# A change to a kernel

A Trainium2 kernel in Tile. Each change is traced through the code before it is run; then its result is given, and at the end why.

## The inputs

From the reference program:

~~~python
D_MODEL = 2048
BATCH = 1
SEQ = 1024
DEPTH = 1
CHUNK = 64
EPS = 1e-6
D_A = D_MODEL // 2
A_HEADS = 8
A_DK = D_A // A_HEADS
A_DV = D_A // A_HEADS
D_B = D_MODEL // 2
CONV_W = 3
N_BRANCH = 2
IN_SIZES = (D_A, D_A, D_A, D_A, D_B, D_B, D_B, D_B)
IN_COLS = sum(IN_SIZES)
kernel_name = "hgrn2_shortconv_gated_hybrid"
_drawn_inputs = setup_inputs
def setup_inputs(seed: int = 0) -> dict:
    key = jax.random.key(seed)
    ks = jax.random.split(key, 16)
    f32 = jnp.float32
    nrm = lambda k, shape, scale: (jax.random.normal(k, shape, f32) * scale)
    return {
        "x": nrm(ks[0], (BATCH, SEQ, D_MODEL), 1.0),
        "c": nrm(ks[1], (BATCH, D_MODEL), 1.0),
        "w_ada": nrm(ks[2], (DEPTH, D_MODEL, 3 * D_MODEL), D_MODEL ** -0.5),
        "b_ada": nrm(ks[3], (DEPTH, 3 * D_MODEL), 0.02),
        "g_pre": 1.0 + nrm(ks[4], (DEPTH, D_MODEL), 0.02),
        "w_in": nrm(ks[5], (DEPTH, D_MODEL, IN_COLS), D_MODEL ** -0.5),
        "lb_logits": nrm(ks[6], (DEPTH + 1, D_A), 0.1),
        "g_head_a": 1.0 + nrm(ks[7], (DEPTH, A_DV), 0.02),
        "conv_w": nrm(ks[8], (DEPTH, CONV_W, D_B), CONV_W ** -0.5),
        "conv_b": nrm(ks[9], (DEPTH, D_B), 0.02),
        "w_up_a": nrm(ks[10], (DEPTH, D_A, D_MODEL), D_A ** -0.5),
        "w_up_b": nrm(ks[11], (DEPTH, D_B, D_MODEL), D_B ** -0.5),
        "w_merge": nrm(ks[12], (DEPTH, D_MODEL, N_BRANCH * D_MODEL), D_MODEL ** -0.5),
        "b_merge": nrm(ks[13], (DEPTH, N_BRANCH * D_MODEL), 0.02),
        "w_o": nrm(ks[14], (DEPTH, D_MODEL, D_MODEL), D_MODEL ** -0.5),
        "g_post": 1.0 + nrm(ks[15], (DEPTH, D_MODEL), 0.02),
    }
def setup_inputs(seed=0):
    import zlib
    import numpy as np
    out = dict(_drawn_inputs(seed))
    spreads = {}
    factors = {'g_pre': 3.018,
     'lb_logits': 3.998,
     'g_head_a': 64.0,
     'conv_b': 37.842,
     'b_merge': 8.0,
     'g_post': 14.766}
    for name, (base, spread) in spreads.items():
        noise = np.random.default_rng([zlib.crc32(name.encode()), seed]).standard_normal(out[name].shape)
        drawn = base * np.exp(spread * noise) if base else spread * noise
        out[name] = __import__('jax').numpy.asarray(drawn.astype(out[name].dtype))
    for name, factor in factors.items():
        out[name] = (out[name] * factor).astype(out[name].dtype)
    return out
~~~

## The kernel

This version passes the check below. Parts that the changes do not touch are left out, as marked.

~~~python
from contextlib import ExitStack
import concourse.bass as bass
import concourse.tile as tile
from concourse import mybir
from concourse.masks import make_identity
from concourse._compat import with_exitstack
F32 = mybir.dt.float32
F32R = mybir.dt.float32r
U8 = mybir.dt.uint8
AF = mybir.ActivationFunctionType
ALU = mybir.AluOpType
AX = mybir.AxisListType
P = 128
S = 1024
D = 2048
KT = D // P
HS = 512
NH = 8
CH = 64
EPS = 1e-6
@with_exitstack
def tile_hgrn2_shortconv_block(
# ... lines 23 to 26 left out
):
# ... lines 28 to 30 left out
    out = out[0]
    w_ada_v = w_ada[0].rearrange("(k p) (t e) -> p k t e", p=P, t=3)
    halves_v = lambda w: w[0].rearrange("(g two p) e -> p two g e", p=P, two=2)
    w_in_v, w_merge_v = halves_v(w_in), halves_v(w_merge)
    w_up_a_v, w_up_b_v = halves_v(w_up_a), halves_v(w_up_b)
    w_o_v = w_o[0].rearrange("(g two p) (q c e) -> p two g q c e", p=P, two=2, q=2, c=2)
    const = ctx.enter_context(tc.tile_pool(name="const", bufs=1))
    wp = ctx.enter_context(tc.tile_pool(name="wp", bufs=2))
    big = ctx.enter_context(tc.tile_pool(name="big", bufs=38, side="right"))
    dram = ctx.enter_context(tc.tile_pool(name="dram", bufs=1, space=bass.MemoryType.DRAM))
    psum = ctx.enter_context(tc.tile_pool(name="psum", bufs=4, space=bass.MemoryType.PSUM))
    NU = 48
    u_scr = [dram.tile([P, 3, HS], F32, name=f"u_scr{i}") for i in range(NU)]
    s_scr = [dram.tile([P, 2, S], F32, name=f"s_scr{i}") for i in range(NU)]
    hb_scr = [[dram.tile([P, S], F32, name=f"hb_scr{p}_{g}") for g in range(8)] for p in range(3)]
    y_scr = [dram.tile([P, S], F32, name=f"y_scr{i}") for i in range(16)]
    g_scr = [dram.tile([P, S], F32, name=f"g_scr{i}") for i in range(32)]
    pb_scr = [dram.tile([P, S], F32, name=f"pb_scr{i}") for i in range(16)]
    m_scr = [dram.tile([P, S], F32, name=f"m_scr{i}") for i in range(16)]
    t_scr = [[dram.tile([P, S], F32, name=f"t{n}_scr{i}") for i in range(8)] for n in range(4)]
    gg_scr = dram.tile([P, D], F32, name="gg_scr")
    def ps(tag, name):
        return psum.tile([P, HS], F32, tag=tag, name=name)
    def bigt(dt, name):
        return big.tile([P, S], dt, tag="big", name=name)
    def pair(name):
        return big.tile([P, 2, HS], F32R, tag="big", name=name)
    const.tile([P, 32], F32, name="pad")
    ident = const.tile([P, P], F32, name="ident")
    make_identity(nc, ident)
    rows_c = const.tile([16, P], F32, name="rows_c")
    nc.scalar.dma_start(out=rows_c, in_=c[0].rearrange("(n p) -> n p", p=P))
    rows_a = const.tile([80, P], F32, name="rows_a")
    rows_b = const.tile([49, P], F32, name="rows_b")
# ... lines 65 to 72 left out
    eps_t = const.tile([P, 1], F32, name="eps_t")
    nc.vector.memset(eps_t, EPS)
    ones = const.tile([P, P], F32, name="ones")
    nc.vector.memset(ones, 1.0)
    pc = ps("aux", "pc")
    nc.tensor.transpose(out=pc[:, 0:16], in_=rows_c, identity=ident[0:16, 0:16])
    c_act = const.tile([P, 16], F32, name="c_act")
    nc.scalar.activation(out=c_act, in_=pc[:, 0:16], func=AF.Exp, scale=-1.0)
    nc.vector.tensor_scalar(out=c_act, in0=c_act, scalar1=1.0, scalar2=None, op0=add)
    nc.vector.reciprocal(out=c_act, in_=c_act)
    nc.vector.tensor_mul(out=c_act, in0=pc[:, 0:16], in1=c_act)
    cols = const.tile([P, 80 + 49], F32, name="cols")
    nc.tensor.transpose(out=pc[:, 16:96], in_=rows_a, identity=ident[0:80, 0:80])
    nc.tensor.transpose(out=pc[:, 96:145], in_=rows_b, identity=ident[0:49, 0:49])
    nc.vector.tensor_copy(out=cols, in_=pc[:, 16:145])
    gpre_c = cols[:, 0:16]
    bshift_c = cols[:, 16:32]
    bscale_c = cols[:, 32:48]
    bm_c = cols[:, 48:80]
    cw_c = cols[:, 80:104]
    cb_c = cols[:, 104:112]
    gh_c = cols[:, 128:129]
    ones_r = const.tile([P, P], F32R, name="ones_r")
    nc.vector.tensor_copy(out=ones_r, in_=ones)
    ss = const.tile([P, 8, 2], F32, name="ss")
    rr = const.tile([P, 8], F32, name="rr")
    lo_h, hi_h = slice(0, HS), slice(HS, S)
    halves = [lo_h, hi_h]
    def mm3(o, ah, al, bh, bl, first, last, pin=False):
        mm = nc.tensor.matmul(o, ah, bh, start=first, stop=False, skip_group_check=True)
        if pin:
            tc.keep_in_program_order(mm)
        nc.tensor.matmul(o, ah, bl, start=False, stop=False, skip_group_check=True)
        nc.tensor.matmul(o, al, bh, start=False, stop=last, skip_group_check=True)
    def split_w(raw, shape=(8, P), out_t=None):
        if out_t is None:
            out_t = [wp.tile([P, *shape], F32R, tag=t, name=t) for t in ("w_hi", "w_lo")]
        hi, lo = out_t
        nc.scalar.copy(out=hi, in_=raw)
        nc.vector.tensor_sub(out=lo, in0=raw, in1=hi.bitcast(F32))
        return hi, lo
    def split_h(t, raw, eng):
        eng(out=t[:, 0], in_=raw)
        nc.vector.tensor_sub(out=t[:, 1], in0=raw, in1=t[:, 0].bitcast(F32))
    STAGES = ("p1", "p6", "p2", "p7", "p5", "p4", "p3")
    def factor(stage, he, ho, tmp):
        b11, b12, b21, b22 = he[:, lo_h], he[:, hi_h], ho[:, lo_h], ho[:, hi_h]
        v = nc.vector
        if stage == "p1":
            return b11
        if stage == "p6":
            v.tensor_sub(out=b11, in0=b12, in1=b11)
            t = tmp()
            v.tensor_sub(out=t, in0=b22, in1=b11)
            v.tensor_sub(out=b12, in0=b22, in1=b12)
            return t
        if stage == "p2":
            return b21
        if stage == "p7":
            return b12
        if stage == "p5":
            return b11
        if stage == "p4":
            t = tmp()
            v.tensor_sub(out=t, in0=b22, in1=b11)
            v.tensor_sub(out=b21, in0=t, in1=b21)
            return b21
        return b22
    def product(o, w, f, more=False, pin=False, gs=None):
        n = len(f)
        for g in gs or range(n):
            mm3(o, w[0][:, g], w[1][:, g], f[g][:, 0], f[g][:, 1], g == 0 and not more, g == n - 1, pin)
    ph_pool = tc.tile_pool(name="ph0", bufs=2)
    ph = ph_pool.__enter__()
    xrow = [[None] * 2 for _ in range(8)]
    xT = [None] * KT
    def load_x(si):
        for q in range(2):
            t = bigt(F32, f"x_{si}_{q}")
            nc.sync.dma_start(out=t, in_=x[si * P:(si + 1) * P, q * S:(q + 1) * S])
            xrow[si][q] = t
    def norm_x(si):
        for q in range(2):
            xq = xrow[si][q]
            junk = wp.tile([P, S], F32, tag="raw", name="junk", bufs=5)
            if q:
                nc.scalar.activation(out=junk, in_=xq, func=AF.Square, accum_out=ss[:, si, q:q + 1])
            else:
                nc.vector.scalar_tensor_tensor(out=junk, in0=xq, scalar=1.0, in1=xq, op0=mult, op1=mult, accum_out=ss[:, si, q:q + 1])
        rs = rr[:, si:si + 1]
        nc.vector.tensor_add(out=rs, in0=ss[:, si, 0:1], in1=ss[:, si, 1:2])
        nc.scalar.activation(out=rs, in_=rs, func=AF.Sqrt, scale=1.0 / D, bias=eps_t)
        nc.vector.reciprocal(out=rs, in_=rs)
        if si % 2:
            nc.vector.tensor_scalar(out=xrow[si][1], in0=xrow[si][1], scalar1=rs, scalar2=None, op0=mult)
        else:
            nc.scalar.activation(out=xrow[si][1], in_=xrow[si][1], func=AF.Copy, scale=rs)
        nc.gpsimd.tensor_scalar(out=xrow[si][0], in0=xrow[si][0], scalar1=rs, scalar2=0.0, op0=mult, op1=add)
    def transpose_x(hf):
        for k in range(KT):
            p = ps("mm", "px")
            for st in range(4):
                nc.tensor.transpose(out=p[:, st * P:(st + 1) * P],
                                    in_=xrow[hf * 4 + st][k // 8][:, (k % 8) * P:(k % 8 + 1) * P], identity=ident)
            if hf == 0:
                xT[k] = bigt(F32, f"xT_{k}")
            if k % 2:
                nc.vector.tensor_copy(out=xT[k][:, halves[hf]], in_=p)
            else:
                nc.scalar.copy(out=xT[k][:, halves[hf]], in_=p)
    a_c = const.tile([P, 16], F32, name="a_c")
    sh_c = const.tile([P, 16], F32, name="sh_c")
    n_ada = [0]
    def ada_load(t, q, k):
        n_ada[0] += 1
        if n_ada[0] % 3:
            raw = bigt(F32, "ada_raw").rearrange("p (k e) -> p k e", k=2)
        else:
            raw = ph.tile([P, 2, HS], F32, tag="ada", name="ada_raw", bufs=4)
        nc.sync.dma_start(out=raw, in_=w_ada_v[:, k:k + 2, t, q * HS:(q + 1) * HS])
        return raw
    def ada_pair(q):
        prow = ps("aux", "prow")
        row_p, row_v = (ph.tile([P, HS], F32, tag=t, name=t) for t in ("row_p", "row_v"))
        for k in range(0, KT, 2):
            sr, hr = ada_load(1, q, k), ada_load(0, q, k)
            for j in (k, k + 1):
                sc = c_act[:, j:j + 1]
                nc.tensor.matmul(prow[0:1, :], sc, sr[:, j - k, :], start=(j == 0), stop=(j == KT - 1))
                if j == 0:
                    nc.vector.tensor_scalar(out=row_v, in0=hr[:, 0, :], scalar1=sc, scalar2=None, op0=mult)
                else:
                    nc.vector.scalar_tensor_tensor(out=row_v, in0=hr[:, j - k, :], scalar=sc, in1=row_v, op0=mult, op1=add)
        nc.scalar.copy(out=row_p[0:1, :], in_=prow[0:1, :])
        pa = ps("aux", "pa")
        for n_p, row, c0 in ((1, row_p, 0), (P, row_v, 4)):
            for b in range(4):
                nc.tensor.matmul(pa[:, c0 + b:c0 + b + 1], row[0:n_p, b * P:(b + 1) * P], ones[0:n_p, 0:1],
                                 start=(b == 0 and c0 == 0), stop=(b == 3), skip_group_check=True)
        k4 = slice(4 * q, 4 * q + 4)
        nc.vector.tensor_add(out=a_c[:, k4], in0=pa[:, 0:4], in1=bscale_c[:, k4])
        nc.vector.scalar_tensor_tensor(out=a_c[:, k4], in0=a_c[:, k4], scalar=1.0, in1=gpre_c[:, k4], op0=add, op1=mult)
        nc.vector.tensor_add(out=sh_c[:, k4], in0=pa[:, 4:8], in1=bshift_c[:, k4])
    fa = {s: [None] * 8 for s in STAGES}
    keep = [None] * 4
    def factors_a(gs, vec=()):
        parts = []
        for g in gs:
            ke, ko = 2 * g, 2 * g + 1
            he, ho = xT[ke], xT[ko]
            if g % 2 == 0:
                keep[g // 2] = big.tile([P, 2, HS], F32, tag="big", name=f"keep{g // 2}")
            b11, b12, b21, b22 = he[:, lo_h], he[:, hi_h], ho[:, lo_h], keep[g // 2][:, g % 2]
            for o, i, k in ((he, he, ke), (b22, ho[:, hi_h], ko), (b21, b21, ko)):
                if g in vec:
                    nc.vector.tensor_scalar(out=o, in0=i, scalar1=a_c[:, k:k + 1], scalar2=sh_c[:, k:k + 1], op0=mult, op1=add)
                else:
                    nc.scalar.activation(out=o, in_=i, func=AF.Identity, scale=a_c[:, k:k + 1], bias=sh_c[:, k:k + 1])
            parts.append((g, b11, b12, b21, b22))
        def keep_f(s, g, raw):
            fa[s][g] = pair(f"f{s}_{g}")
            split_h(fa[s][g], raw, nc.scalar.copy)
        for g, b11, b12, b21, b22 in parts:
            keep_f("p1", g, b11)
        for g, b11, b12, b21, b22 in parts:
            nc.vector.tensor_sub(out=b12, in0=b22, in1=b12)
            nc.vector.tensor_add(out=b11, in0=b12, in1=b11)
            keep_f("p6", g, b11)
        for g, b11, b12, b21, b22 in parts:
            keep_f("p2", g, b21)
        for g, b11, b12, b21, b22 in parts:
            keep_f("p7", g, b12)
    def factors_b(g):
        xx = big.tile([P, 2, HS], F32, tag="big", name="xx")
        t2, b21 = fa["p6"][g].bitcast(F32), fa["p2"][g].bitcast(F32)
        b22 = keep[g // 2][:, g % 2]
        v = nc.vector
        v.tensor_add(out=xx[:, 0], in0=t2[:, 0], in1=t2[:, 1])
        v.tensor_add(out=xx[:, 1], in0=b21[:, 0], in1=b21[:, 1])
        v.tensor_sub(out=xx[:, 1], in0=xx[:, 0], in1=xx[:, 1])
        v.tensor_sub(out=xx[:, 0], in0=b22, in1=xx[:, 0])
        for n, raw in enumerate((xx[:, 0], xx[:, 1], b22)):
            t = pair(f"fb{n}_{g}")
            split_h(t, raw, nc.scalar.copy)
            nc.gpsimd.dma_start(out=hb_scr[n][g], in_=t.rearrange("p a b -> p (a b)").bitcast(F32))
    for si in range(8):
        load_x(si)
    for si in range(4):
        norm_x(si)
    transpose_x(0)
    for si in range(4, 8):
        norm_x(si)
    transpose_x(1)
    ada_pair(0)
    for q in range(1, 4):
        ada_pair(q)
        factors_a((2 * q - 2, 2 * q - 1))
    factors_a((6, 7), vec=(7,))
    ph_pool.__exit__(None, None, None)
    ph_pool = tc.tile_pool(name="ph1", bufs=1, reuse_waits="tile")
    ph = ph_pool.__enter__()
    units = [(w_in_v, (2 * j) * 1024 + i * P, (2 * j + 1) * 1024 + i * P) for i in range(NH) for j in range(4)]
    units += [(w_merge_v, 256 * m, 256 * m + P) for m in range(16)]
    def load_q(view, par, e0):
        raw = wp.tile([P, 8, P], F32, tag="raw", name="w_raw", bufs=5)
        nc.sync.dma_start(out=raw, in_=view[:, par, :, e0:e0 + P])
        return raw
    def unit_a(u):
        view, e1, e2 = units[u]
        a11, a21 = load_q(view, 0, e1), load_q(view, 0, e2)
        a22, a12 = load_q(view, 1, e2), load_q(view, 1, e1)
        o = ph.tile([P, 3, HS], F32, tag="o", name="o", bufs=2)
        s1, s2, s4 = (ph.tile([P, 8, P], F32, tag=f"s{n}", name=f"s{n}") for n in (1, 2, 4))
        px, py = ps("mm", "px"), ps("mm", "py")
        w1 = split_w(a11)
        if u:
            product(px, w1, fa["p1"])
        nc.vector.tensor_add(out=s1, in0=a21, in1=a22)
        nc.vector.tensor_sub(out=s2, in0=s1, in1=a11)
        nc.gpsimd.dma_start(out=s_scr[u][:, 0], in_=s1.rearrange("p a b -> p (a b)"))
        w6 = split_w(s2)
        if u == 0:
            for gs in (range(6), (6, 7)):
                product(px, w1, fa["p1"], pin=True, gs=gs)
                product(py, w6, fa["p6"], pin=True, gs=gs)
        nc.scalar.copy(out=o[:, 2], in_=px)
        if u:
            product(py, w6, fa["p6"])
        nc.vector.tensor_add(out=o[:, 1], in0=o[:, 2], in1=py)
        nc.vector.tensor_sub(out=s4, in0=a12, in1=s2)
        nc.gpsimd.dma_start(out=s_scr[u][:, 1], in_=s4.rearrange("p a b -> p (a b)"))
        product(px, split_w(a12), fa["p2"], more=True)
        nc.scalar.copy(out=o[:, 0], in_=px)
        nc.vector.tensor_sub(out=a21, in0=a11, in1=a21)
        product(py, split_w(a21), fa["p7"], more=True)
        nc.vector.tensor_add(out=o[:, 2], in0=o[:, 2], in1=py)
        nc.gpsimd.dma_start(out=u_scr[u], in_=o)
    gacc = [None]
    def gate_step(n):
        eb, kq = n // 8, n % 8
        raw = bigt(F32, "ga_raw").rearrange("p (k e) -> p k e", k=2)
        nc.sync.dma_start(out=raw, in_=w_ada_v[:, 2 * kq:2 * kq + 2, 2, eb * HS:(eb + 1) * HS])
        if kq == 0:
            gacc[0] = bigt(F32, "gacc")
        acc = gacc[0][:, lo_h]
        for j in range(2):
            k = 2 * kq + j
            if k == 0:
                nc.vector.tensor_scalar(out=acc, in0=raw[:, 0, :], scalar1=c_act[:, 0:1], scalar2=None, op0=mult)
            else:
                nc.vector.scalar_tensor_tensor(out=acc, in0=raw[:, j, :], scalar=c_act[:, k:k + 1], in1=acc, op0=mult, op1=add)
        if kq == 7:
            pg = ps("aux", "pg")
            nc.tensor.matmul(pg, ones, acc, start=True, stop=True)
            bg = bigt(F32, "bg")
            e0 = eb * HS
            nc.gpsimd.dma_start(out=bg[:, lo_h], in_=b_ada[:, 2 * D + e0:2 * D + e0 + HS].to_broadcast([P, HS]))
            nc.gpsimd.dma_start(out=bg[:, hi_h], in_=g_post[:, e0:e0 + HS].to_broadcast([P, HS]))
            gg = gacc[0][:, hi_h]
            nc.vector.tensor_add(out=gg, in0=pg, in1=bg[:, lo_h])
            nc.vector.tensor_mul(out=gg, in0=gg, in1=bg[:, hi_h])
            nc.gpsimd.dma_start(out=gg_scr[:, e0:e0 + HS], in_=gg)
    def sums_o(g):
        b11, b12, b21, b22 = (bigt(F32, "wo").rearrange("p (a b) -> p a b", a=2) for _ in range(4))
        for t, par, c in ((b12, 0, 1), (b22, 1, 1), (b11, 0, 0), (b21, 1, 0)):
            nc.sync.dma_start(out=t, in_=w_o_v[:, par, g, :, c, :])
        v = nc.vector
        v.tensor_sub(out=b22, in0=b22, in1=b12)
        v.tensor_sub(out=b12, in0=b12, in1=b11)
        v.tensor_add(out=b11, in0=b22, in1=b11)
        v.tensor_sub(out=b21, in0=b11, in1=b21)
        for n, t in enumerate((b12, b11, b22, b21)):
            nc.gpsimd.dma_start(out=t_scr[n][g], in_=t.rearrange("p a b -> p (a b)"))
    for u in range(NU):
        unit_a(u)
        if u < 16:
            if u % 2 == 0:
                factors_b(u // 2)
        elif u < 32:
            gate_step(2 * u - 32)
            gate_step(2 * u - 31)
        elif u % 2 == 0:
            sums_o((u - 32) // 2)
    ph_pool.__exit__(None, None, None)
    ph_pool = tc.tile_pool(name="ph2", bufs=1, reuse_waits="tile")
    ph = ph_pool.__enter__()
    fb = {s: [None] * 8 for s in ("p5", "p4", "p3")}
    for n, s in enumerate(("p5", "p4", "p3")):
        for g in range(8):
            fb[s][g] = pair(f"f{s}_{g}")
            nc.gpsimd.dma_start(out=fb[s][g].rearrange("p a b -> p (a b)").bitcast(F32), in_=hb_scr[n][g])
    third = (ph.tile([P, 8, P], F32R, name="hi3"), big.tile([P, 8, P], F32R, tag="big", name="lo3"))
    n_b = [0]
    def split_b(raw):
        n_b[0] += 1
        return split_w(raw, out_t=third if n_b[0] % 3 == 0 else None)
    def load_b(u):
        view, e1, e2 = units[u]
        s1, s4 = (wp.tile([P, 8, P], F32, tag="raw", name="s_raw", bufs=5) for _ in range(2))
        nc.sync.dma_start(out=s1.rearrange("p a b -> p (a b)"), in_=s_scr[u][:, 0])
        a22 = load_q(view, 1, e2)
        d1, d2 = bigt(F32, "d1"), bigt(F32, "d2")
        nc.sync.dma_start(out=d2[:, lo_h], in_=u_scr[u][:, 2])
        nc.sync.dma_start(out=s4.rearrange("p a b -> p (a b)"), in_=s_scr[u][:, 1])
        nc.sync.dma_start(out=d1.rearrange("p (a b) -> p a b", a=2), in_=u_scr[u][:, 0:2])
        return {"p5": s1, "p4": a22, "p3": s4, "d": (d1, d2)}
    scan_m = ph.tile([P, HS], F32, name="scan_m")
    nc.vector.memset(scan_m, 1.0)
    nc.vector.memset(scan_m.rearrange("p (c t) -> p c t", t=CH)[:, :, 0:1], 0.0)
    cmask_f = ph.tile([P, P], F32, name="cmask_f")
    nc.gpsimd.memset(cmask_f, 1.0)
    nc.gpsimd.affine_select(
        out=cmask_f, in_=cmask_f, pattern=[[1, P]], compare_op=ALU.is_ge,
        fill=0.0, base=0, channel_multiplier=-1,
    )
    nc.gpsimd.memset(cmask_f[0:CH, CH:P], 0.0)
    cmask = ph.tile([P, 4, P], U8, name="cmask")
    for j in range(4):
        nc.vector.tensor_copy(out=cmask[:, j, :], in_=cmask_f)
    sc_buf = [ph.tile([P, 4, P], F32, name=f"sc_buf{i}") for i in range(2)]
    for t in sc_buf:
        nc.gpsimd.memset(t, 0.0)
    lbt = const.tile([P, 6, 8], F32, name="lbt")
    noml = const.tile([P, 8], F32, name="noml")
# ... lines 397 to 405 left out
    nc.vector.tensor_scalar(out=lbt[:, 5, :], in0=lbt[:, 4, :], scalar1=-1.0, scalar2=1.0, op0=mult, op1=add)
    nc.vector.tensor_scalar(out=noml, in0=lbt[:, 5, :], scalar1=-1.0, scalar2=None, op0=mult)
    slots = {}
    def wide(tag):
        if tag not in slots:
            slots[tag] = bigt(F32, tag)
        return slots[tag]
    for tag in ("lf", "b", "e1", "e2", "e3", "vn", "zs"):
        wide(tag)
    def small(name, dt=F32):
        return ph.tile([P, HS], dt, tag="m", name=name, bufs=5)
    class Head:
        def __init__(self, hd):
            self.hd = hd
        def f(self, sig):
            hd = self.hd
            nc.scalar.activation(out=sig, in_=sig, func=AF.Sigmoid)
            lf, b, e1, e2, e3 = wide("lf"), wide("b"), wide("e1"), wide("e2"), wide("e3")
            dec = ph.tile([P, S // CH, 1], F32, tag="dec", name="dec")
            nc.scalar.activation(out=lf, in_=sig, func=AF.Ln, scale=oml_c[:, hd:hd + 1], bias=lb_c[:, hd:hd + 1])
            nc.vector.tensor_scalar(out=sig, in0=sig, scalar1=noml[:, hd:hd + 1], scalar2=oml_c[:, hd:hd + 1], op0=mult, op1=add)
            for hs in halves:
                nc.vector.tensor_tensor_scan(out=b[:, hs], data0=scan_m, data1=lf[:, hs], initial=0.0, op0=mult, op1=add)
            self.dec, self.sig = dec, sig
            self.e1, self.e2, self.e3, self.eb = e1, e2, e3, b
        def f2(self):
            e1, e2, e3, b = self.e1, self.e2, self.e3, self.eb
            b3, e23, e33 = (t.rearrange("p (c t) -> p c t", t=CH) for t in (b, e2, e3))
            nch = S // CH
            nc.vector.tensor_sub(out=e33, in0=b3[:, :, CH - 1:CH].to_broadcast([P, nch, CH]), in1=b3)
            nc.vector.tensor_sub(out=e23, in0=b3, in1=b3[:, :, CH // 2 - 1:CH // 2].to_broadcast([P, nch, CH]))
            nc.scalar.activation(out=e3, in_=e3, func=AF.Exp)
            nc.scalar.activation(out=e1, in_=e2, func=AF.Exp)
            nc.scalar.activation(out=e2, in_=e2, func=AF.Exp, scale=-1.0)
            nc.scalar.activation(out=b, in_=b, func=AF.Exp)
        def f3(self):
            e2, e3, sig, dec = self.e2, self.e3, self.sig, self.dec
            b3 = self.eb.rearrange("p (c t) -> p c t", t=CH)
            nc.vector.tensor_mul(out=e3, in0=e3, in1=sig)
            nc.vector.tensor_mul(out=e2, in0=e2, in1=sig)
            nc.gpsimd.tensor_copy(out=dec, in_=b3[:, :, CH - 1:CH])
            d2 = dec.rearrange("p (b two) x -> p b two x", two=2)
            decp = ph.tile([P, S // P, 1], F32, tag="decp", name="decp")
            nc.gpsimd.tensor_mul(out=decp, in0=d2[:, :, 0], in1=d2[:, :, 1])
            self.dec, self.decp = d2, decp
        def q(self, src):
            for t in (self.e1, self.eb):
                nc.vector.tensor_mul(out=t, in0=t, in1=src)
        def flip(self, dst, src):
            for hf in range(2):
                p = ps("aux", "pk")
                for j in range(4):
                    nc.tensor.transpose(out=p[:, j * P:(j + 1) * P], in_=src[:, hf * HS + j * P:hf * HS + (j + 1) * P], identity=ident)
                nc.scalar.copy(out=dst[:, halves[hf]], in_=p)
        def k_nat(self):
            self.flip(self.e3, self.e3)
        def v(self, src):
            self.vn = wide("vn")
            self.flip(self.vn, src)
        def z(self, src):
            self.zs = wide("zs")
            nc.scalar.activation(out=self.zs, in_=src, func=AF.Sigmoid)
            nc.vector.tensor_mul(out=self.zs, in0=self.zs, in1=src)
        def scores(self):
            px = [ps("aux", "sc0"), ps("aux", "sc1")]
            pc = ps("aux", "scx")
            for blk in range(8):
                hf, c0 = blk // 4, (blk % 4) * P
                bs = slice(blk * P, (blk + 1) * P)
                t0, t1 = slice(blk * P, blk * P + CH), slice(blk * P + CH, blk * P + P)
                nc.tensor.matmul(px[hf][:, c0:c0 + P], self.e2[:, bs], self.e1[:, bs], start=blk % 4 == 0, stop=blk % 4 == 3, skip_group_check=True)
                nc.tensor.matmul(pc[0:CH, blk * CH:(blk + 1) * CH], self.e3[:, t0], self.eb[:, t1], start=blk == 0, stop=blk == 7, skip_group_check=True)
            for hf in range(2):
                nc.vector.copy_predicated(out=sc_buf[hf].rearrange("p a b -> p (a b)"),
                                          mask=cmask.rearrange("p a b -> p (a b)"), data=px[hf])
                nc.scalar.copy(out=sc_buf[hf][0:CH, :, CH:P], in_=pc[0:CH, hf * 256:hf * 256 + 256].rearrange("p (a b) -> p a b", b=CH))
            k4, q4 = (t.rearrange("p (b two t) -> p b two t", two=2, t=CH) for t in (self.e3, self.eb))
            nc.vector.tensor_mul(out=k4[:, :, 0], in0=k4[:, :, 0], in1=self.dec[:, :, 1].to_broadcast([P, 8, CH]))
            nc.vector.tensor_mul(out=q4[:, :, 1], in0=q4[:, :, 1], in1=self.dec[:, :, 0].to_broadcast([P, 8, CH]))
        def states(self):
            st = ph.tile([P, 7, P], F32, tag="st", name="st")
            pd = [ps("aux", "pd0"), ps("aux", "pd1")]
            for b in range(7):
                bs = slice(b * P, (b + 1) * P)
                nc.tensor.matmul(pd[b // 4][:, (b % 4) * P:(b % 4 + 1) * P], self.e3[:, bs], self.vn[:, bs],
                                 start=(b % 4 == 0), stop=(b in (3, 6)), skip_group_check=True)
            for b in range(7):
                dsc = pd[b // 4][:, (b % 4) * P:(b % 4 + 1) * P]
                if b == 0:
                    nc.vector.tensor_copy(out=st[:, 0, :], in_=dsc)
                else:
                    nc.vector.scalar_tensor_tensor(out=st[:, b, :], in0=st[:, b - 1, :], scalar=self.decp[:, b, :], in1=dsc, op0=mult, op1=add)
            self.st = st
        def o(self):
            self.po = [ps("aux", "po0"), ps("aux", "po1")]
            self.sq = []
            for hf in range(2):
                po = self.po[hf]
                for j in range(4):
                    b = hf * 4 + j
                    nc.tensor.matmul(po[:, j * P:(j + 1) * P], self.vn[:, b * P:(b + 1) * P], sc_buf[hf][:, j, :],
                                     start=(j == 0), stop=False, skip_group_check=True)
                for j in range(4):
                    b = hf * 4 + j
                    if b > 0:
                        nc.tensor.matmul(po[:, j * P:(j + 1) * P], self.st[:, b - 1, :], self.eb[:, b * P:(b + 1) * P],
                                         start=False, stop=(j == 3), skip_group_check=True)
                sq = small("sq")
                nc.scalar.activation(out=sq, in_=po, func=AF.Square)
# ... lines 515 to 518 left out
        def norm(self):
            rs = []
            for hf in range(2):
                pss = ps("aux", "pss")
                nc.tensor.matmul(pss, ones_r, self.sq[hf][0], start=True, stop=False)
                nc.tensor.matmul(pss, ones_r, self.sq[hf][1], start=False, stop=True)
                r = small("r")
                nc.scalar.activation(out=r, in_=pss, func=AF.Ln, scale=1.0 / P, bias=eps_t)
# ... lines 527 to 533 left out
    class Conv:
        def __init__(self, ct, d_bb, d_cc):
            self.ct, self.bb, self.cc = ct, d_bb, d_cc
        def first(self, d_vb):
            ct = self.ct
            u = ph.tile([P, S + 2], F32, tag="u", name="u")
            nc.gpsimd.memset(u[:, 0:2], 0.0)
            nc.vector.tensor_mul(out=u[:, 2:S + 2], in0=self.cc, in1=d_vb)
            y = self.y = wide("lf")
            nc.vector.tensor_scalar(out=y, in0=u[:, 0:S], scalar1=cw_c[:, ct:ct + 1], scalar2=cb_c[:, ct:ct + 1], op0=mult, op1=add)
            for j in (1, 2):
                nc.vector.scalar_tensor_tensor(out=y, in0=u[:, j:j + S], scalar=cw_c[:, j * 8 + ct:j * 8 + ct + 1], in1=y, op0=mult, op1=add)
        def last(self, d_zb):
            y = self.y
            nc.vector.tensor_mul(out=y, in0=y, in1=self.bb)
            nc.vector.tensor_mul(out=y, in0=y, in1=d_zb)
            nc.scalar.activation(out=d_zb, in_=d_zb, func=AF.Sigmoid)
            nc.vector.tensor_mul(out=y, in0=y, in1=d_zb)
            nc.gpsimd.dma_start(out=y_scr[8 + self.ct], in_=y)
    later = []
    now = {}
    def done(u, d1, d2):
        if u >= 32:
            def gates():
                for j, t in enumerate((d1, d2)):
                    et = 2 * (u - 32) + j
                    nc.scalar.activation(out=t, in_=t, func=AF.Sigmoid, bias=bm_c[:, et:et + 1])
                    nc.gpsimd.dma_start(out=g_scr[et], in_=t)
            later.append(gates)
            return
        i, j = u // 4, u % 4
        if j == 0:
            hd = now["hd"] = Head(i)
            later.extend([lambda: hd.f(d2), hd.f2, lambda: (hd.f3(), hd.q(d1))])
            return
        hd = now["hd"]
        if j == 1:
            later.extend([lambda: hd.v(d1), lambda: hd.z(d2), hd.scores])
        elif j == 2:
            now["cv"] = Conv(i, d1, d2)
            later.extend([hd.k_nat, hd.states])
        else:
            cv = now["cv"]
            later.extend([lambda: cv.first(d1), lambda: (cv.last(d2), hd.o()), hd.norm])
    seq = [(u, s) for u in range(NU) for s in ("p5", "p4", "p3")]
    ready, loaded = [], {}
    def ahead(n):
        if n < len(seq):
            u, s = seq[n]
            if s == "p5":
                loaded[u] = load_b(u)
            ready.append(split_b(loaded[u][s]))
    ahead(0)
    ahead(1)
    for n, (u, s) in enumerate(seq):
# ... lines 589 to 591 left out
        if s == "p5":
            pz, pw = ps("mm", "pz"), ps("mm", "pw")
            product(pz, w, fb[s])
            nc.vector.tensor_add(out=d2[:, hi_h], in0=d2[:, lo_h], in1=pz)
        elif s == "p4":
            product(pw, w, fb[s])
            nc.vector.tensor_sub(out=d2[:, lo_h], in0=d2[:, lo_h], in1=pw)
        else:
            product(pz, w, fb[s], more=True)
            nc.vector.tensor_add(out=d1[:, hi_h], in0=d1[:, hi_h], in1=pz)
        if later:
# ... lines 603 to 605 left out
    for f in later:
        f()
    ph_pool.__exit__(None, None, None)
    ph_pool = tc.tile_pool(name="ph3", bufs=1, reuse_waits="tile")
    ph = ph_pool.__enter__()
    def up(view, y0, g0, finish):
        ys = []
        for i in range(8):
            t = bigt(F32, f"y{i}")
            nc.sync.dma_start(out=t, in_=y_scr[y0 + i])
            ys.append(t)
        tmp = lambda: ph.tile([P, HS], F32, tag="t", name="t2", bufs=2)
        fy = {}
        for s in STAGES:
            fy[s] = []
            for g in range(4):
                raw = factor(s, ys[2 * g], ys[2 * g + 1], tmp)
                t = pair(f"y{s}_{g}")
                split_h(t, raw, nc.scalar.copy)
                fy[s].append(t)
        for du in range(8):
            raws = []
            for par in range(2):
                raw = wp.tile([P, 4, 2, P], F32, tag="raw", name="w_raw", bufs=5)
                nc.sync.dma_start(out=raw.rearrange("p g c e -> p g (c e)"), in_=view[:, par, :, du * 256:(du + 1) * 256])
                raws.append(raw)
            a11, a21 = raws[0][:, :, 0], raws[0][:, :, 1]
            a12, a22 = raws[1][:, :, 0], raws[1][:, :, 1]
            gs = []
            for j in range(2):
                t = bigt(F32, "g")
                nc.gpsimd.dma_start(out=t, in_=g_scr[g0 + 2 * du + j])
                gs.append(t)
            s1, s2, s3, s4 = (ph.tile([P, 4, P], F32, tag=f"s{n}", name=f"s{n}") for n in (1, 2, 3, 4))
            two = [[wp.tile([P, 2, 4, P], F32R, tag=t, name=t) for t in ("w_hi", "w_lo")] for _ in range(4)]
            n_two = [0]
            def sp(raw):
                n = n_two[0]
                n_two[0] += 1
                return split_w(raw, out_t=[t[:, n % 2] for t in two[n // 2]])
            px, py, pz, pw = ps("mm", "px"), ps("mm", "py"), ps("mm", "pz"), ps("mm", "pw")
            o2 = ph.tile([P, S], F32, tag="o2", name="o2")
            ut = ph.tile([P, HS], F32, tag="ut", name="ut")
            v = nc.vector
            product(px, sp(a11), fy["p1"])
            v.tensor_add(out=s1, in0=a21, in1=a22)
            v.tensor_sub(out=s2, in0=s1, in1=a11)
            nc.scalar.copy(out=o2[:, lo_h], in_=px)
            product(py, sp(s2), fy["p6"])
            v.tensor_sub(out=s3, in0=a11, in1=a21)
            v.tensor_sub(out=s4, in0=a12, in1=s2)
            v.tensor_add(out=ut, in0=o2[:, lo_h], in1=py)
            product(px, sp(a12), fy["p2"], more=True)
            v.tensor_mul(out=gs[0][:, lo_h], in0=gs[0][:, lo_h], in1=px)
            product(py, sp(s3), fy["p7"], more=True)
            v.tensor_add(out=o2[:, lo_h], in0=o2[:, lo_h], in1=py)
            product(pz, sp(s1), fy["p5"])
            v.tensor_add(out=o2[:, hi_h], in0=o2[:, lo_h], in1=pz)
            product(pw, sp(a22), fy["p4"])
            v.tensor_sub(out=o2[:, lo_h], in0=o2[:, lo_h], in1=pw)
            v.tensor_mul(out=gs[1], in0=gs[1], in1=o2)
            product(pz, sp(s4), fy["p3"], more=True)
            v.tensor_add(out=ut, in0=ut, in1=pz)
            v.tensor_mul(out=gs[0][:, hi_h], in0=gs[0][:, hi_h], in1=ut)
            finish(du, gs)
    def keep_b(du, gs):
        for j in range(2):
            nc.gpsimd.dma_start(out=pb_scr[2 * du + j], in_=gs[j])
    def merge(du, gs):
        for j in (1, 0):
            t = bigt(F32, "pb")
            nc.sync.dma_start(out=t, in_=pb_scr[2 * du + j])
            nc.vector.tensor_add(out=gs[j], in0=gs[j], in1=t)
            nc.gpsimd.dma_start(out=m_scr[2 * du + j], in_=gs[j])
# ... lines 680 to 682 left out
    ph_pool = tc.tile_pool(name="ph4", bufs=1, reuse_waits="tile")
    ph = ph_pool.__enter__()
    gg = ph.tile([P, D], F32, name="gg")
# ... lines 686 to 691 left out
    sso = const.tile([P, 8, 4], F32, name="sso")
    ro = const.tile([P, 8], F32, name="ro")
    og = [[None] * 2 for _ in range(8)]
    def out_tile(si, cp):
        if og[si][cp] is None:
            og[si][cp] = big.tile([P, 2, HS], F32, tag="big", name=f"og{si}_{cp}")
        return og[si][cp]
    def left(s, g, ts):
        me, mo = ms[2 * g], ms[2 * g + 1]
        a11, a21, a12, a22 = me[:, lo_h], me[:, hi_h], mo[:, lo_h], mo[:, hi_h]
# ... lines 702 to 707 left out
        t = ph.tile([P, HS], F32, tag="t", name="t2", bufs=2)
# ... lines 709 to 717 left out
    def right(s, g):
        raw = wp.tile([P, 2, HS], F32, tag="raw", name="w_raw", bufs=5)
        if s in ("p1", "p2", "p3"):
            par, c = {"p1": (0, 0), "p2": (1, 0), "p3": (1, 1)}[s]
            nc.sync.dma_start(out=raw, in_=w_o_v[:, par, g, :, c, :])
        else:
            n = ("p5", "p6", "p7", "p4").index(s)
            nc.sync.dma_start(out=raw.rearrange("p a b -> p (a b)"), in_=t_scr[n][g])
        return raw
    def mm6(oa, ob, ah, al, bh, bl, first, last):
        for a, b, st, sp in ((ah, bh, first, False), (ah, bl, False, False), (al, bh, False, last)):
            for c, o in enumerate((oa, ob)):
                nc.tensor.matmul(o, a, b[:, c], start=st, stop=sp, skip_group_check=True)
    def square(si, cp, cc):
        junk = ph.tile([P, HS], F32, tag="junk", name="junk")
        n = 2 * cp + cc
        nc.scalar.activation(out=junk, in_=og[si][cp][:, cc], func=AF.Square, accum_out=sso[:, si, n:n + 1])
    def finish(si):
        rs = ro[:, si:si + 1]
        nc.vector.tensor_reduce(out=rs, in_=sso[:, si, :], axis=AX.X, op=add)
        nc.scalar.activation(out=rs, in_=rs, func=AF.Sqrt, scale=1.0 / D, bias=eps_t)
        nc.vector.reciprocal(out=rs, in_=rs)
        for cp in range(2):
            xr = bigt(F32, "xr")
            nc.gpsimd.dma_start(out=xr, in_=x[si * P:(si + 1) * P, cp * S:(cp + 1) * S])
            o = og[si][cp].rearrange("p a b -> p (a b)")
            nc.vector.scalar_tensor_tensor(out=xr, in0=o, scalar=rs, in1=xr, op0=mult, op1=add)
            (nc.sync, nc.scalar)[cp].dma_start(out=out[si * P:(si + 1) * P, cp * S:(cp + 1) * S], in_=xr)
    def gain(si, cp, cc):
        t = og[si][cp][:, cc]
        nc.vector.tensor_mul(out=t, in0=t, in1=gg[:, (2 * cp + cc) * HS:(2 * cp + cc + 1) * HS])
# ... lines 749 to 769 left out
    def prepare(s, tiles, g):
        n = len(tiles) * P
        lt = ph.tile([P, 2, HS], F32R, tag="lt", name="lt", bufs=3)
        split_h(lt[:, :, 0:n], left(s, g, slice(tiles[0] * P, (tiles[-1] + 1) * P)), nc.scalar.copy)
        return (lt, *split_w(right(s, g), shape=(2, HS)))
    def complete(si, cp, cc):
        square(si, cp, cc)
        gain(si, cp, cc)
    later = []
    ready = prepare(*steps[0])
    for n, (s, tiles, g) in enumerate(steps):
# ... lines 781 to 803 left out
_INS = ['x', 'c', 'w_ada', 'b_ada', 'g_pre', 'w_in', 'lb_logits', 'g_head_a', 'conv_w', 'conv_b',
        'w_up_a', 'w_up_b', 'w_merge', 'b_merge', 'w_o', 'g_post']
_OUTS = [((1, 1024, 2048), 'float32')]
def kernel(**inputs):
# ... lines 808 to 814 left out
    for name in _INS:
        a = _np.ascontiguousarray(inputs[name])
        arrays[f"in_{name}_dram"] = a
        args.append(nc.dram_tensor(f"in_{name}_dram", a.shape, _mybir.dt.from_np(a.dtype), kind="ExternalInput").ap())
    for i, (shape, dtype) in enumerate(_OUTS):
        dt = _mybir.dt.from_np(_np.dtype(dtype))
        args.append(nc.dram_tensor(f"out_{i}_dram", shape, dt, kind="ExternalOutput").ap())
# ... lines 822 to 827 left out
~~~

## The check

Each version is built for the chip and then run in the instruction-level simulator with its race detector on. The run must end, and the outputs must be finite and agree with the reference within bounds. A version can fail by a data race, a semaphore race, a deadlock, NaN or inf, wrong values, a read of memory that it has not written, or a refusal by the build. The simulator fills memory that was never written with NaN and refuses most reads of bytes that still belong to an earlier tile. Tile gives a tile its slot at its first write; tiles of one tag take their slots in the order in which the code first writes them, while other ready work may be reordered; a deadlock over slots is found when the kernel is built. The race detector takes semaphore waits and drains, with what follows from them, as order. Queue order serves between TensorE's matmuls and transposes, except in the row-tile case below; on another engine it does not order a compute instruction's write after an earlier compute instruction's read, whatever the distance. It also counts as data races, when nothing orders them, two engines on one PSUM bank and 32-partition quadrant, reads included; two matmuls from different row tiles of one tiling mode into one bank and quadrant; and two Pool instructions in which different Q7 cores both read or both write the same 16 partitions, the cores being counted from each operand's start partition. A wait on an engine's compute instruction covers its earlier compute instructions. Most reads of SBUF or PSUM bytes last written under another tensor's name are refused, padding included.

## Change 1, to the kernel above

~~~diff
--- before.py
+++ after.py
@@ -98,6 +98,8 @@
     rr = const.tile([P, 8], F32, name="rr")
     lo_h, hi_h = slice(0, HS), slice(HS, S)
     halves = [lo_h, hi_h]
+    def load(o, i):
+        tc.keep_in_program_order(nc.sync.dma_start(out=o, in_=i))
     def mm3(o, ah, al, bh, bl, first, last, pin=False):
         mm = nc.tensor.matmul(o, ah, bh, start=first, stop=False, skip_group_check=True)
         if pin:
@@ -149,7 +151,7 @@
     def load_x(si):
         for q in range(2):
             t = bigt(F32, f"x_{si}_{q}")
-            nc.sync.dma_start(out=t, in_=x[si * P:(si + 1) * P, q * S:(q + 1) * S])
+            load(t, x[si * P:(si + 1) * P, q * S:(q + 1) * S])
             xrow[si][q] = t
     def norm_x(si):
         for q in range(2):
@@ -185,15 +187,15 @@
     n_ada = [0]
     def ada_load(t, q, k):
         n_ada[0] += 1
-        if n_ada[0] % 3:
+        if n_ada[0] % 5:
             raw = bigt(F32, "ada_raw").rearrange("p (k e) -> p k e", k=2)
         else:
-            raw = ph.tile([P, 2, HS], F32, tag="ada", name="ada_raw", bufs=4)
-        nc.sync.dma_start(out=raw, in_=w_ada_v[:, k:k + 2, t, q * HS:(q + 1) * HS])
+            raw = ph.tile([P, 2, HS], F32, tag="ada", name="ada_raw", bufs=2)
+        load(raw, w_ada_v[:, k:k + 2, t, q * HS:(q + 1) * HS])
         return raw
     def ada_pair(q):
         prow = ps("aux", "prow")
-        row_p, row_v = (ph.tile([P, HS], F32, tag=t, name=t) for t in ("row_p", "row_v"))
+        row_p, row_v = (ph.tile([P, HS], F32, tag=t, name=t, bufs=n) for t, n in (("row_p", 1), ("row_v", 2)))
         for k in range(0, KT, 2):
             sr, hr = ada_load(1, q, k), ada_load(0, q, k)
             for j in (k, k + 1):
@@ -255,6 +257,50 @@
             t = pair(f"fb{n}_{g}")
             split_h(t, raw, nc.scalar.copy)
             nc.gpsimd.dma_start(out=hb_scr[n][g], in_=t.rearrange("p a b -> p (a b)").bitcast(F32))
+    units = [(w_in_v, (2 * j) * 1024 + i * P, (2 * j + 1) * 1024 + i * P) for i in range(NH) for j in range(4)]
+    units += [(w_merge_v, 256 * m, 256 * m + P) for m in range(16)]
+    def load_q(view, par, e0, pin=True):
+        raw = wp.tile([P, 8, P], F32, tag="raw", name="w_raw", bufs=5)
+        (load if pin else nc.sync.dma_start)(raw, view[:, par, :, e0:e0 + P])
+        return raw
+    def load_a(u):
+        view, e1, e2 = units[u]
+        return [load_q(view, *a) for a in ((0, e1), (0, e2), (1, e2), (1, e1))]
+    def unit_a(u, raws):
+        a11, a21, a22, a12 = raws
+        o = ph.tile([P, 3, HS], F32, tag="o", name="o", bufs=2)
+        s4, s1, s2 = (ph.tile([P, 8, P], F32, tag=f"s{n}", name=f"s{n}") for n in (4, 1, 2))
+        px, py = ps("mm", "px"), ps("mm", "py")
+        v = nc.vector
+        w1 = split_w(a11)
+        if u:
+            product(px, w1, fa["p1"])
+        v.tensor_add(out=s1, in0=a21, in1=a22)
+        v.tensor_sub(out=s2, in0=s1, in1=a11)
+        nc.gpsimd.dma_start(out=s_scr[u][:, 0], in_=s1.rearrange("p a b -> p (a b)"))
+        w6 = split_w(s2)
+        if u == 0:
+            w2 = split_w(a12, out_t=(ph.tile([P, 8, P], F32R, name="hi3a"), wp.tile([P, 8, P], F32R, tag="raw", name="lo3a", bufs=5)))
+            yield
+            p2 = ps("mm", "p2")
+            for gs in (range(6), (6, 7)):
+                for p, w, f in ((px, w1, "p1"), (py, w6, "p6"), (p2, w2, "p2")):
+                    product(p, w, fa[f], pin=True, gs=gs)
+        nc.scalar.copy(out=o[:, 2], in_=px)
+        if u:
+            product(py, w6, fa["p6"])
+        v.tensor_add(out=o[:, 1], in0=o[:, 2], in1=py)
+        v.tensor_sub(out=s4, in0=a12, in1=s2)
+        nc.gpsimd.dma_start(out=s_scr[u][:, 1], in_=s4.rearrange("p a b -> p (a b)"))
+        if u:
+            product(px, split_w(a12), fa["p2"], more=True)
+            nc.scalar.copy(out=o[:, 0], in_=px)
+        else:
+            v.tensor_add(out=o[:, 0], in0=o[:, 2], in1=p2)
+        v.tensor_sub(out=a21, in0=a11, in1=a21)
+        product(py, split_w(a21), fa["p7"], more=True)
+        v.tensor_add(out=o[:, 2], in0=o[:, 2], in1=py)
+        nc.gpsimd.dma_start(out=u_scr[u], in_=o)
     for si in range(8):
         load_x(si)
     for si in range(4):
@@ -265,53 +311,22 @@
     transpose_x(1)
     ada_pair(0)
     for q in range(1, 4):
+        if q == 3:
+            raws = load_a(0)
         ada_pair(q)
         factors_a((2 * q - 2, 2 * q - 1))
-    factors_a((6, 7), vec=(7,))
     ph_pool.__exit__(None, None, None)
     ph_pool = tc.tile_pool(name="ph1", bufs=1, reuse_waits="tile")
     ph = ph_pool.__enter__()
-    units = [(w_in_v, (2 * j) * 1024 + i * P, (2 * j + 1) * 1024 + i * P) for i in range(NH) for j in range(4)]
-    units += [(w_merge_v, 256 * m, 256 * m + P) for m in range(16)]
-    def load_q(view, par, e0):
-        raw = wp.tile([P, 8, P], F32, tag="raw", name="w_raw", bufs=5)
-        nc.sync.dma_start(out=raw, in_=view[:, par, :, e0:e0 + P])
-        return raw
-    def unit_a(u):
-        view, e1, e2 = units[u]
-        a11, a21 = load_q(view, 0, e1), load_q(view, 0, e2)
-        a22, a12 = load_q(view, 1, e2), load_q(view, 1, e1)
-        o = ph.tile([P, 3, HS], F32, tag="o", name="o", bufs=2)
-        s1, s2, s4 = (ph.tile([P, 8, P], F32, tag=f"s{n}", name=f"s{n}") for n in (1, 2, 4))
-        px, py = ps("mm", "px"), ps("mm", "py")
-        w1 = split_w(a11)
-        if u:
-            product(px, w1, fa["p1"])
-        nc.vector.tensor_add(out=s1, in0=a21, in1=a22)
-        nc.vector.tensor_sub(out=s2, in0=s1, in1=a11)
-        nc.gpsimd.dma_start(out=s_scr[u][:, 0], in_=s1.rearrange("p a b -> p (a b)"))
-        w6 = split_w(s2)
-        if u == 0:
-            for gs in (range(6), (6, 7)):
-                product(px, w1, fa["p1"], pin=True, gs=gs)
-                product(py, w6, fa["p6"], pin=True, gs=gs)
-        nc.scalar.copy(out=o[:, 2], in_=px)
-        if u:
-            product(py, w6, fa["p6"])
-        nc.vector.tensor_add(out=o[:, 1], in0=o[:, 2], in1=py)
-        nc.vector.tensor_sub(out=s4, in0=a12, in1=s2)
-        nc.gpsimd.dma_start(out=s_scr[u][:, 1], in_=s4.rearrange("p a b -> p (a b)"))
-        product(px, split_w(a12), fa["p2"], more=True)
-        nc.scalar.copy(out=o[:, 0], in_=px)
-        nc.vector.tensor_sub(out=a21, in0=a11, in1=a21)
-        product(py, split_w(a21), fa["p7"], more=True)
-        nc.vector.tensor_add(out=o[:, 2], in0=o[:, 2], in1=py)
-        nc.gpsimd.dma_start(out=u_scr[u], in_=o)
+    first = unit_a(0, raws)
+    next(first)
+    factors_a((6, 7), vec=(7,))
+    next(first, None)
     gacc = [None]
     def gate_step(n):
         eb, kq = n // 8, n % 8
         raw = bigt(F32, "ga_raw").rearrange("p (k e) -> p k e", k=2)
-        nc.sync.dma_start(out=raw, in_=w_ada_v[:, 2 * kq:2 * kq + 2, 2, eb * HS:(eb + 1) * HS])
+        load(raw, w_ada_v[:, 2 * kq:2 * kq + 2, 2, eb * HS:(eb + 1) * HS])
         if kq == 0:
             gacc[0] = bigt(F32, "gacc")
         acc = gacc[0][:, lo_h]
@@ -335,7 +350,7 @@
     def sums_o(g):
         b11, b12, b21, b22 = (bigt(F32, "wo").rearrange("p (a b) -> p a b", a=2) for _ in range(4))
         for t, par, c in ((b12, 0, 1), (b22, 1, 1), (b11, 0, 0), (b21, 1, 0)):
-            nc.sync.dma_start(out=t, in_=w_o_v[:, par, g, :, c, :])
+            load(t, w_o_v[:, par, g, :, c, :])
         v = nc.vector
         v.tensor_sub(out=b22, in0=b22, in1=b12)
         v.tensor_sub(out=b12, in0=b12, in1=b11)
@@ -344,15 +359,17 @@
         for n, t in enumerate((b12, b11, b22, b21)):
             nc.gpsimd.dma_start(out=t_scr[n][g], in_=t.rearrange("p a b -> p (a b)"))
     for u in range(NU):
-        unit_a(u)
+        if u:
+            for _ in unit_a(u, load_a(u)):
+                pass
         if u < 16:
             if u % 2 == 0:
                 factors_b(u // 2)
-        elif u < 32:
-            gate_step(2 * u - 32)
-            gate_step(2 * u - 31)
-        elif u % 2 == 0:
-            sums_o((u - 32) // 2)
+        if 10 <= u < 26:
+            gate_step(2 * u - 20)
+            gate_step(2 * u - 19)
+        elif u in range(26, 42, 2):
+            sums_o((u - 26) // 2)
     ph_pool.__exit__(None, None, None)
     ph_pool = tc.tile_pool(name="ph2", bufs=1, reuse_waits="tile")
     ph = ph_pool.__enter__()
@@ -370,7 +387,7 @@
         view, e1, e2 = units[u]
         s1, s4 = (wp.tile([P, 8, P], F32, tag="raw", name="s_raw", bufs=5) for _ in range(2))
         nc.sync.dma_start(out=s1.rearrange("p a b -> p (a b)"), in_=s_scr[u][:, 0])
-        a22 = load_q(view, 1, e2)
+        a22 = load_q(view, 1, e2, pin=False)
         d1, d2 = bigt(F32, "d1"), bigt(F32, "d2")
         nc.sync.dma_start(out=d2[:, lo_h], in_=u_scr[u][:, 2])
         nc.sync.dma_start(out=s4.rearrange("p a b -> p (a b)"), in_=s_scr[u][:, 1])
~~~

### Trace

1. Hunks in order.
- `load(o, i)`: a sync-queue DMA passed to `tc.keep_in_program_order`. `load_x` uses it.
- `ada_load`: `% 3` becomes `% 5`. Tag "ada" drops from 4 to 2 buffers, `row_p` to 1, `row_v` stays 2.
- `units`, `load_q`, `unit_a` move up. `load_a(u)` is new. `unit_a` becomes a generator taking `raws`. Unit 0 gains `hi3a` (ph1), `lo3a` (tag "raw") and PSUM tile `p2` (tag "mm").
- `load_a(0)` runs before `ada_pair(3)`. `factors_a((6, 7))` runs at unit 0's `yield`, after ph1 opens.
- `gate_step` moves to u = 10..25, `sums_o` to u = 26..40 even, both with `load`. `load_b` keeps an unpinned load.

2. Names and Python order. Does the generator see the right `ph`? `unit_a(0, raws)` is created and advanced after `ph = ph_pool.__enter__()` for ph1, and `ph` is looked up at run time. `next(first)` stops at `yield`; `next(first, None)` runs the rest. For u > 0, `for _ in unit_a(u, load_a(u)): pass` exhausts the body without a yield. `load_a` returns (0,e1), (0,e2), (1,e2), (1,e1), unpacked as a11, a21, a22, a12, which matches the old assignments. `s4, s1, s2` matches `n in (4, 1, 2)`.

3. Values of unit 0. Before, px held P1, then P1+P2, and `o[:, 0]` took the sum. Now `o[:, 2]` = px = P1, and `v.tensor_add(out=o[:, 0], in0=o[:, 2], in1=p2)` gives P1+P2, with p2 = a12 times `fa["p2"]`. `o[:, 2]` changes only later, with `in1=py`. `o[:, 1]` = P1+P6 is taken before py gains p7. The raw a12 is not overwritten before `s4 = a12 - s2`. Values agree. The add has one PSUM input, so the limit of one PSUM tensor input for a VectorE instruction holds.

4. PSUM accumulation. With gs = range(6), then (6, 7), px, py and p2 interleave. `g == 0 and not more` sets start once in each, and `g == n - 1` with n = 8 stops at g = 7. Could one start clear another's bits? The Trainium skill's PSUM page says a start clears its own 2 KiB bank. A [P, 512] F32 tile is exactly one bank, and live tiles have separate banks. Tag "mm" has 4 slots: px, py, p2 take three, unit 1's px the fourth, and unit 1's py waits for unit 0's px, last read by the `o[:, 2]` copy. That closes.

5. Are the factors filled when unit 0 multiplies? `fa[...][6]` and `[7]` are written by `factors_a((6, 7), vec=(7,))` between the two `next` calls. `product` for unit 0 stands after the `yield`. Before it, only `split_w(a11)`, the s1/s2 sums, the store of s1, `split_w(s2)` and `split_w(a12)` run, none reading `fa`. `factors_a` needs columns 12..15 of `a_c` and `sh_c`, written in `ada_pair(3)`. Groups 4, 5 need 8..11, written in `ada_pair(2)`.

6. Tag "raw", 5 slots. The 16 junk tiles die in `norm_x`. Unit 0's four raws take four slots and `lo3a` the fifth. Unit 1's first load needs a slot back: unit 0's a11, a22, a12 and `lo3a` all have their last readers in unit 0's program text. a21 is read by its own split. No instruction before those readers needs a sixth slot, so no cycle. Tag "w_hi"/"w_lo", 2 slots: w1 and w6 cross the yield, and the third (a21's) comes after both products. `factors_a` does not use these tags, so holding both is harmless.

7. Tag "big", 38 slots. After `factors_a((4, 5))`: xT 4, pairs 24, keeps 3, so 31.
- Groups 6, 7: keep makes 32, p1 34, p6 36, p2 38. xT[13] is released after its p2 split, xT[15] likewise, leaving 36.
- p7 makes 37, then 38 at most. It ends at 32 pairs and 4 keeps = 36.
Earlier: 16 x tiles plus 16 xT = 32, then ada loads two at a time. Even holding both in "big" that is 18 above an empty pool once x is gone. Groups 4, 5 start at 26 and stay at or below 35.

8. Does the earlier `gate_step` overfill "big"? At u = 0..8, `factors_b` holds xx and one t over at most 36: 38. At u = 10, `factors_b(5)` runs first and ends keep 2; keeps 0 and 1 ended at u = 2 and 6. So 33 are live, plus gacc, raw and at kq = 7 bg. At u = 12, 33 + gacc + xx + t = 36. At u = 14, the same, then keep 3 goes. At u = 25: 32 + 3. `sums_o`: 32 + 4 = 36. No shortage.

9. Trip counts. `2 * u - 20` at u = 10 gives 0, 1; u = 17 gives 14, 15; u = 25 gives 30, 31: all 32 steps. `(u - 26) // 2` for 26..40 gives 0..7. `gg_scr` and `t_scr` are therefore fully written. Their readers come in ph4.

10. Could the pins make a cycle? Every pinned load waits for slots whose last readers stand earlier in the code (steps 6 to 8). The pinned matmuls of unit 0 wait for splits, raws and factors that are also earlier. Even a chain across engines follows program order, which is feasible. An "ada" tile comes every fifth load, so at most one of each sr/hr pair is in that tag and 2 slots suffice. `row_p` with one buffer is last read by the pa matmuls, before the next `ada_pair` writes it.

11. Space. ph0 shrinks: 8 + 2 + 4 = 14 KiB against 24. ph1: o 2 × 6144 = 12288, s1, s2, s4 12288, `hi3a` 4096, total 28672 bytes. ph2, which fits over the same const, wp and big, has at least hi3 4096, scan_m 2048, cmask_f 512, cmask 512, sc_buf 4096, "m" 10240, st 3584, u 4104, dec 64, decp 32 = 29288 bytes. So ph1 is below a sum that already builds.

12. Bytes of ph0 reused by ph1. `ph1` opens with `reuse_waits="tile"`. s1, s2, hi3a and o are fully written before being read: `hi3a` by `nc.scalar.copy(out=hi, in_=raw)`, o's three thirds before the store to `u_scr[0]`. The late `factors_a((6, 7))` takes its tiles from `big` only, so closing ph0 first cuts nothing off. `lo3a` is F32R in an F32 tag, both 4096 bytes, written by `tensor_sub` before the matmuls.

13. DMA ordering. The DMA page warns that two DMAs on one queue are not ordered in completion. The pins govern issue only; readers still get Tile's completion waits, and no wait was removed by hand. `s_scr`, `u_scr` and `hb_scr` keep their writers and readers.

14. Weighing. No fault was found. The riskiest piece is unit 0 held open over `factors_a((6, 7))` with "big" at exactly 38; it closes on the release of xT[13] and xT[15] before the p7 pairs. What remains is how the builder treats a pin on a DMA, which the Trainium skill does not say. The forecast is a pass.

Verdict before the run: it passes the check (chance of passing: 86 in 100).

### Result

The version passed the check.

## Why change 1 passed

A near version deadlocked:

~~~text
DeadlockException: Deadlock detected!
Tile fb0_0_1270 (needed by I-1271, InstTensorCopy from kernel.py::117) is waiting for a slot of tag 'big' of pool 'big' (bufs=38); all of that tag's slots are held by fp1_0_822, fp1_1_825, fp1_2_937, fp1_3_940, fp1_4_1060, fp1_5_1063, fp1_6_1120, fp1_7_1123, fp2_0_838, fp2_1_841, fp2_2_953, fp2_3_956, fp2_4_1076, fp2_5_1079, fp2_6_1136, fp2_7_1139, fp6_0_830, fp6_1_835, fp6_2_945, fp6_3_950, fp6_4_1068, fp6_5_1073, fp6_6_1128, fp6_7_1133, fp7_0_844, fp7_1_847, fp7_2_959, fp7_3_962, fp7_4_1082, fp7_5_1085, fp7_6_1142, fp7_7_1145, keep0_815, keep1_930, keep2_1053, keep3_1113, lo3a_1099, xx_1265.
[cut]
~~~

From that version to this one:

~~~diff
--- before.py
+++ after.py
@@ -267,9 +267,4 @@
         view, e1, e2 = units[u]
         return [load_q(view, *a) for a in ((0, e1), (0, e2), (1, e2), (1, e1))]
-    third_a = []
-    def split_a(u, n, raw):
-        if not third_a:
-            third_a.extend((ph.tile([P, 8, P], F32R, name="hi3a"), big.tile([P, 8, P], F32R, tag="big", name="lo3a")))
-        return split_w(raw, out_t=third_a if (4 * u + n) % 3 == 2 else None)
     def unit_a(u, raws):
         a11, a21, a22, a12 = raws
@@ -278,5 +273,5 @@
         px, py = ps("mm", "px"), ps("mm", "py")
         v = nc.vector
-        w1 = split_a(u, 0, a11)
+        w1 = split_w(a11)
         if u:
             product(px, w1, fa["p1"])
@@ -284,7 +279,7 @@
         v.tensor_sub(out=s2, in0=s1, in1=a11)
         nc.gpsimd.dma_start(out=s_scr[u][:, 0], in_=s1.rearrange("p a b -> p (a b)"))
-        w6 = split_a(u, 1, s2)
+        w6 = split_w(s2)
         if u == 0:
-            w2 = split_a(u, 2, a12)
+            w2 = split_w(a12, out_t=(ph.tile([P, 8, P], F32R, name="hi3a"), wp.tile([P, 8, P], F32R, tag="raw", name="lo3a", bufs=5)))
             yield
             p2 = ps("mm", "p2")
@@ -299,10 +294,10 @@
         nc.gpsimd.dma_start(out=s_scr[u][:, 1], in_=s4.rearrange("p a b -> p (a b)"))
         if u:
-            product(px, split_a(u, 2, a12), fa["p2"], more=True)
+            product(px, split_w(a12), fa["p2"], more=True)
             nc.scalar.copy(out=o[:, 0], in_=px)
         else:
             v.tensor_add(out=o[:, 0], in0=o[:, 2], in1=p2)
         v.tensor_sub(out=a21, in0=a11, in1=a21)
-        product(py, split_a(u, 3, a21), fa["p7"], more=True)
+        product(py, split_w(a21), fa["p7"], more=True)
         v.tensor_add(out=o[:, 2], in0=o[:, 2], in1=py)
         nc.gpsimd.dma_start(out=u_scr[u], in_=o)
@@ -364,11 +359,7 @@
         for n, t in enumerate((b12, b11, b22, b21)):
             nc.gpsimd.dma_start(out=t_scr[n][g], in_=t.rearrange("p a b -> p (a b)"))
-    raws = load_a(1)
     for u in range(NU):
         if u:
-            now_raws = raws
-            if u + 1 < NU:
-                raws = load_a(u + 1)
-            for _ in unit_a(u, now_raws):
+            for _ in unit_a(u, load_a(u)):
                 pass
         if u < 16:
~~~

One of the tightest places is `factors_b` at u = 0. By then tag `big` (38 slots) holds 32 factor pairs (four stages times eight groups, all read again by every later unit) and four `keep` tiles, 36 in all. `xx` and the first `pair(f"fb{n}_{g}")` make exactly 38.

The near version created its third low-part buffer with `big.tile([P, 8, P], F32R, tag="big", name="lo3a")`. Its first use is unit 0, n = 2, where `(4 * u + n) % 3 == 2`. It is used again at unit 1, n = 1 (4 + 1 = 5), and beyond, so it stays live across `factors_b(0)`. Its message lists 38 holders: 32 `fp` pairs, `keep0` to `keep3`, `lo3a_1099` and `xx_1265`. `fb0_0_1270` needs a 39th. `xx` cannot go before the splits that read it.

In this version `lo3a` comes from `wp`, tag `raw`, for unit 0 only: four raws plus `lo3a` fill its five slots. Its last reader, the pinned p2 product, stands before unit 1's loads. The deciding rule is the code's slot arithmetic, with a tile held until its last access; the message confirms the holders.

On a chip. No chip run of this version is shown, and a pass in the simulator leaves that open.

The trace in hindsight. The forecast was right. Step 8 decided it with "xx and one t over at most 36: 38", and step 6 placed `lo3a` in tag `raw`; both recount correctly. One count in step 8 is one too high, harmlessly: "At u = 14, the same". In code order the first `gacc` is last read by `gate_step(7)` at u = 13, and the next is first written by `gate_step(8)`, after `factors_b(7)`, so u = 14 needs 33 + xx + t = 35. Step 14 put the risk elsewhere: "with "big" at exactly 38" over `factors_a((6, 7))`. In code order that stretch needs only 37, since 36 are live after p6 and xT[13] is free before the second p2 pair; 38 arises only if the pairs overlap. The place with no slack is `factors_b`, where 38 is required. The pass settles step 14's doubt about the builder accepting `keep_in_program_order` on a DMA, for this use. Only step 9's remark on where `gg_scr` is read rested on left-out lines; no read of it is printed.

To carry over. When a change adds a buffer to a shared tag or makes one live longer, count that tag's slots at every later point where long-lived tiles peak, here `factors_b` with 36 of 38 already held, and include each buffer reused by later iterations.
